# A change to a kernel

A Trainium2 kernel in Tile for eight cores. Each change is traced through the code before it is run; then its result is given, and at the end why.

## The inputs

From the reference program:

~~~python
D_MODEL = 1024
BATCH = 1
SEQ = 512
DEPTH = 2
N_MIXERS = 2
N_RET_LAYERS = (DEPTH + 1) // 2
N_DIFF_LAYERS = DEPTH // 2
RMS_EPS = 1e-6
RET_HEADS = 4
RET_DK = D_MODEL // RET_HEADS
RET_DV = 2 * RET_DK
RET_CHUNK = 128
ROPE_BASE = 10000.0
RET_IN = 2 * RET_HEADS * RET_DK + 2 * RET_HEADS * RET_DV
DIFF_HEADS = 8
DIFF_DH = D_MODEL // (2 * DIFF_HEADS)
DIFF_DV = 2 * DIFF_DH
DIFF_IN = 4 * DIFF_HEADS * DIFF_DH + DIFF_HEADS * DIFF_DV
Q_BLOCK = 128
NEG_BIG = -1e30
REL_BUCKETS = 32
REL_MAX_EXACT = REL_BUCKETS // 2
REL_MAX_DIST = 128
D_FF = -(-8 * D_MODEL // (3 * 256)) * 256
kernel_name = "hybrid_retention_diffattn_sandwich"
_drawn_inputs = setup_float32
def setup_float32(seed: int = 0) -> dict:
    key = jax.random.key(0)
    ks = jax.random.split(key, 12)
    f32 = jnp.float32
    nrm = jax.random.normal
    return {
        "x": nrm(ks[0], (BATCH, SEQ, D_MODEL), f32),
        "norm_gains": 1.0 + 0.05 * nrm(ks[1], (DEPTH, 4, D_MODEL), f32),
        "ret_w_in": nrm(ks[2], (N_RET_LAYERS, D_MODEL, RET_IN), f32) * D_MODEL ** -0.5,
        "ret_w_out": nrm(ks[3], (N_RET_LAYERS, RET_HEADS * RET_DV, D_MODEL), f32)
                     * (RET_HEADS * RET_DV) ** -0.5,
        "diff_w_in": nrm(ks[4], (N_DIFF_LAYERS, D_MODEL, DIFF_IN), f32) * D_MODEL ** -0.5,
        "diff_w_out": nrm(ks[5], (N_DIFF_LAYERS, DIFF_HEADS * DIFF_DV, D_MODEL), f32)
                      * (DIFF_HEADS * DIFF_DV) ** -0.5,
        "diff_lambda": 0.1 * nrm(ks[6], (N_DIFF_LAYERS, 4, DIFF_DH), f32),
        "diff_subln": 1.0 + 0.05 * nrm(ks[7], (N_DIFF_LAYERS, DIFF_DV), f32),
        "rel_bias_table": 0.5 * nrm(ks[8], (REL_BUCKETS, DIFF_HEADS), f32),
        "ffn_w_gate": nrm(ks[9], (DEPTH, D_MODEL, D_FF), f32) * D_MODEL ** -0.5,
        "ffn_w_up": nrm(ks[10], (DEPTH, D_MODEL, D_FF), f32) * D_MODEL ** -0.5,
        "ffn_w_down": nrm(ks[11], (DEPTH, D_FF, D_MODEL), f32) * D_FF ** -0.5,
    }
def setup_float32(seed=0):
    import zlib
    import numpy as np
    out = dict(_drawn_inputs(seed))
    spreads = {}
    factors = {}
    for name, (base, spread) in spreads.items():
        noise = np.random.default_rng([zlib.crc32(name.encode()), seed]).standard_normal(out[name].shape)
        drawn = base * np.exp(spread * noise) if base else spread * noise
        out[name] = __import__('jax').numpy.asarray(drawn.astype(out[name].dtype))
    for name, factor in factors.items():
        out[name] = (out[name] * factor).astype(out[name].dtype)
    return out
def setup_inputs():
    return {k: jnp.asarray(v).astype(jnp.bfloat16) for k, v in setup_float32(0).items()}
~~~

## The kernel

This version passes the check below. Parts that the changes do not touch are left out, as marked.

~~~python
import math
import numpy as np
import ml_dtypes
import concourse.bass as bass
from concourse import mybir
from concourse.libnrt import logical_to_physical_core_id
BF = mybir.dt.bfloat16
F32 = mybir.dt.float32
AF = mybir.ActivationFunctionType
ALU = mybir.AluOpType
ET = mybir.EngineType
G = [list(range(8))]
EPS = 1e-6
COL = 0.52
def input_shard_spec():
    c = ("core_a", "core_b", "hbm")
    return {
        "ret_w_out": (None, c, None),
        "diff_w_out": (None, c, None),
        "ffn_w_gate": (None, None, c),
        "ffn_w_up": (None, None, c),
        "ffn_w_down": (None, c, None),
        "rel_bias_table": (None, c),
    }
def _tables():
    half = 128
    inv = 10000.0 ** (-np.arange(half) / half)
    pos = np.arange(512)
    ang = (pos[None, :].astype(np.float32) * inv[:, None].astype(np.float32)).astype(np.float64)
    tab = np.zeros((8, 128, 3, 512), np.float64)
    for h in range(4):
        lg = math.log1p(-(2.0 ** (-5.0 - h)))
        for s in range(2):
            sc = np.exp(lg * (pos - 256.0)) if s == 0 else np.exp(lg * (256.0 - pos)) / 16.0
            tab[2 * h + s, :, 0] = np.cos(ang) * sc
            tab[2 * h + s, :, 1] = -np.sin(ang) * sc
            tab[2 * h + s, :, 2] = np.sin(ang) * sc
    return tab.astype(ml_dtypes.bfloat16)
def _buckets():
    oh = np.zeros((32, 640), np.float32)
    mask = np.zeros((1, 640), np.float32)
    for v in range(640):
        rel = 511 - v
        if rel < 0:
            mask[0, v] = -1e30
            continue
        if rel < 16:
            bk = rel
        else:
            x = np.float32(np.log(np.float32(rel) / np.float32(16)))
            bk = 16 + int(np.float32(x / np.float32(math.log(8.0))) * np.float32(16))
            bk = min(bk, 31)
        oh[bk, v] = 1.0
    return oh.astype(ml_dtypes.bfloat16), mask.astype(ml_dtypes.bfloat16)
class _Op:
    __slots__ = ("eng", "dur", "fn", "preds", "succs", "idx", "bytes", "pre", "post", "end", "inst", "npred", "early", "lab", "st", "dma",
                 "deferred", "gate", "vbs", "alts", "branch")
class _VBank:
    def __init__(self, name):
        self.name, self.users, self.real, self.left, self.last, self.readers = name, 0, None, 0, 0.0, {}
class _PV:
    def __init__(self, vb, ap, chain):
        self.vb, self.t, self.chain = vb, ap, chain
    tensor = property(lambda s: s.vb)
    ap = property(lambda s: s.t.ap)
    offset = property(lambda s: s.t.offset)
    dtype = property(lambda s: s.t.dtype)
    shape = property(lambda s: s.t.shape)
    def _do(self, f):
        return _PV(self.vb, f(self.t), self.chain + [f])
    def __getitem__(self, k):
        return self._do(lambda a: a[k])
    def rearrange(self, pat, **kw):
        return self._do(lambda a: a.rearrange(pat, **kw))
    def bitcast(self, d):
        return self._do(lambda a: a.bitcast(d))
    def unsqueeze(self, n):
        return self._do(lambda a: a.unsqueeze(n))
    def to_broadcast(self, sh):
        return self._do(lambda a: a.to_broadcast(sh))
    def resolve(self):
        a = self.vb.real[:]
        for f in self.chain:
            a = f(a)
        return a
def _res(v):
    return v.resolve() if isinstance(v, _PV) else v
class _Recorder:
    def __init__(self, banks):
        self.ops = []
        self.hist = {}
        self.bank = {}
        self.lab = ""
        self.banks = banks
        self.vbs = []
    def psum(self):
        vb = _VBank(f"ps_v{len(self.vbs)}")
        self.vbs.append(vb)
        return _PV(vb, self.banks[0][:], [])
    @staticmethod
    def region(ap):
        nm = ap.tensor.name
        if isinstance(ap, _PV):
            return nm, 0, 128, 0, 1 << 20
# ... lines 105 to 107 left out
            off = int(ap.offset)
        except Exception:
            return nm, 0, 128, 0, 1 << 40
        if not dims or dims[0][0] == 0:
            return nm, 0, 128, 0, 1 << 40
        ps, pn = dims[0]
        p0, f0 = divmod(off, ps)
        ext = sum((n - 1) * st for st, n in dims[1:]) + 1
        return nm, p0, p0 + pn, f0 * esz, (f0 + ext) * esz
    def add(self, eng, dur, fn, reads, writes, nbytes=0, pre=0.0, post=0.0, deferred=False):
        op = _Op()
        op.eng, op.dur, op.fn, op.bytes, op.pre, op.post = eng, dur, fn, nbytes, pre, post
        op.preds, op.succs, op.idx, op.inst = set(), [], len(self.ops), None
        op.early = 0.0
        op.alts = [(eng, dur, fn)]
        op.branch = False
        op.deferred, op.gate = deferred, []
        op.lab = self.lab
        op.vbs = {v.vb for v in [*reads, *writes] if isinstance(v, _PV)}
        for vb in op.vbs:
            vb.users += 1
        writes = [ap for ap in writes if not ap.tensor.name.startswith("junk")]
        for w, aps in ((False, reads), (True, writes)):
            for ap in aps:
                nm, p0, p1, f0, f1 = self.region(ap)
                h = self.hist.setdefault(nm, [])
                for e in h:
                    if (w or e[4]) and e[0] < p1 and p0 < e[1] and e[2] < f1 and f0 < e[3] and e[5] != op.idx:
                        op.preds.add(e[5])
        for w, aps in ((False, reads), (True, writes)):
            for ap in aps:
                nm, p0, p1, f0, f1 = self.region(ap)
                h = self.hist[nm]
                if w:
                    h[:] = [e for e in h if not (p0 <= e[0] and e[1] <= p1 and f0 <= e[2] and e[3] <= f1)]
                h.append((p0, p1, f0, f1, w, op.idx))
        if eng == "PE":
            nm = writes[0].tensor.name
            if nm in self.bank:
                op.preds.add(self.bank[nm])
            self.bank[nm] = op.idx
        self.ops.append(op)
        return op
    def schedule(self, plan_loads):
        ops = self.ops
        for vb in self.vbs:
            vb.left, vb.real, vb.last, vb.readers = vb.users, None, 0.0, {}
        pool = [(0.0, i) for i in range(len(self.banks))]
        for o in ops:
            o.succs, o.early = [], 0.0
        for o in ops:
            preds = o.preds | {g.idx for g in o.gate}
            o.npred = len(preds)
            for p in preds:
                ops[p].succs.append(o.idx)
        queue = [o.idx for o in ops if o.eng == "SP"]
        free, dma, sent = {}, 0.0, []
        ready = [o for o in ops if not o.npred]
        order = []
        while ready:
            best = None
            for o in ready:
# ... lines 170 to 186 left out
                if best is None or key < best[0]:
                    best = (key, o, est, new, alt)
            _, o, est, new, (o.eng, o.dur, o.fn) = best
            gap = est - free.get("PE", 0.0)
            if o.eng == "PE" and order and gap > 0.45 and pool and free.get("PE", 0.0) > 0:
                bank = min(pool)
                t0 = max(free["PE"], bank[0] + 0.17)
                cols = int(0.6 * (est - t0) / 0.53e-3) // 64 * 64
                while cols >= 64:
# ... lines 196 to 202 left out
            if o.eng == "SP":
                queue.pop(0)
            end = est + o.dur
            free[o.eng] = end
            if o.bytes:
                if plan_loads and o.deferred:
                    free[o.eng] = est
                    end = 0.0
                else:
                    o.dma = (max(dma, end + o.pre), max(dma, end + o.pre) + o.bytes / 335e3)
                    dma = o.dma[1]
                    end = dma + o.post
                if o.eng == "POOL":
                    sent.append(end)
            o.st, o.end = est, end
            for vb in o.vbs:
                vb.left -= 1
                if o.eng != "PE":
                    vb.readers[o.eng] = end
                vb.last = max(vb.last, end)
                if not vb.left:
                    pool.append((vb.last, vb.no))
            order.append(o)
            for k in o.succs:
                q = ops[k]
                if o in q.gate:
                    q.early = max(q.early, o.end + 0.1)
                else:
                    q.early = max(q.early, end + (0.1 if o.bytes else _LAT.get((o.eng, q.eng), 0.08 if o.eng == "POOL" else 0.17)))
                q.npred -= 1
                if not q.npred:
                    ready.append(q)
        assert sum(isinstance(o, _Op) for o in order) == len(ops)
        return order
    def place_loads(self):
        self.schedule(True)
        ops = self.ops
        sends = sorted((o for o in ops if o.bytes and not o.deferred), key=lambda o: o.dma)
        gaps = []
        for u, v in zip(sends, sends[1:] + [None]):
            if v is None or v.dma[0] > u.dma[1] + 0.2:
                gaps.append([u.dma[1], v.dma[0] if v is not None else 1e9, u])
        g = 0
        for o in ops:
            if not o.deferred:
                continue
            need = o.bytes / 335e3
# ... lines 250 to 252 left out
            gaps[g][0] += need
            if u.eng == "POOL":
                o.gate = [max((ops[p] for p in u.preds if ops[p].eng in ("ACT", "DVE")), key=lambda z: z.end)]
    def emit(self, fill):
        self.place_loads()
        for o in self.schedule(False):
            if not isinstance(o, _Op):
                fill(self.banks[o[0]], o[1])
                continue
            o.inst = o.fn(o)
def _cost(name, meth, outs, reads, ptr, accum):
    n = max(math.prod(v.shape[1:]) for v in [*outs, *reads])
    if name == "PE":
        n = math.prod(outs[0].shape[1:])
        return 0.27 if reads[0].dtype == F32 else max(n * 0.53e-3, 0.026)
    wide = [v for v in [*reads, outs[0]] if math.prod(v.shape[1:]) > 1] or [outs[0]]
    psum = any(isinstance(v, _PV) for v in wide)
    f32 = any(v.dtype == F32 for v in wide)
# ... lines 271 to 281 left out
_LAT = {("PE", "PE"): 0.0, ("DVE", "DVE"): 0.127, ("ACT", "ACT"): 0.15, ("ACT", "PE"): 0.18, ("DVE", "PE"): 0.162, ("ACT", "DVE"): 0.152,
        ("DVE", "ACT"): 0.128, ("DVE", "POOL"): 0.155, ("PE", "ACT"): 0.197, ("PE", "DVE"): 0.196}
class _Eng:
    def __init__(self, rec, *engines):
        self.rec, self.engines = rec, engines
    def record(self, variants):
        alts = []
# ... lines 289 to 298 left out
        op = self.rec.add(*alts[0], reads, outs)
        op.alts = alts
        return op
    def __getattr__(self, meth):
        def call(*a, **k):
            return self.record([(name, real, meth, a, k) for name, real in self.engines])
        return call
    def copy_scaled(self, out, in_, scale=1.0):
        (an, ar), (vn, vr) = self.engines
        act = (an, ar, "activation", (out, in_, AF.Copy), {"scale": scale})
        if isinstance(scale, float) and scale == 1.0:
            dve = (vn, vr, "tensor_copy", (), {"out": out, "in_": in_})
        else:
            dve = (vn, vr, "tensor_scalar", (), {"out": out, "in0": in_, "scalar1": scale, "scalar2": None, "op0": ALU.mult})
        return self.record([dve, act])
class _Stream:
    def __init__(self, idx, g0, nb):
        self.i, self.g0, self.nb = idx, g0, nb
        self.n0, self.N = 128 * g0, 128 * nb
        self.C = 128 * nb
        self.Q = 1024 // self.C
        self.J = nb
        self.blocks = range(g0, g0 + nb)
SPLIT = (1, 1, 1, 1)
def kernel(tc, ins, outs):
    nc = tc.nc
    bf = ml_dtypes.bfloat16
    streams = []
    for nb in SPLIT:
        streams.append(_Stream(len(streams), sum(SPLIT[:len(streams)]), nb))
    kinds = sorted(set(SPLIT))
    where = {g: (st, g - st.g0) for st in streams for g in st.blocks}
    p = np.arange(128)
    t_rope = nc.inline_tensor(_tables(), name="t_rope")
    t_id = nc.inline_tensor(np.eye(128).astype(bf), name="t_id")
    t_bones = {nb: nc.inline_tensor(((p[:, None] % (16 * nb) == p[None, :] % (16 * nb)) / 1024).astype(bf), name=f"t_bones{nb}") for nb in kinds}
    t_sel = {nb: nc.inline_tensor((np.arange(8 // nb)[:, None] == p[None, :] // (16 * nb)).astype(bf), name=f"t_sel{nb}") for nb in kinds}
    t_tri = nc.inline_tensor((p[:, None] <= p[None, :]).astype(bf), name="t_tri")
    oh, mk = _buckets()
    t_oh = nc.inline_tensor(oh, name="t_oh")
    t_mk = nc.inline_tensor(mk, name="t_mk")
    scratch = nc.dram_tensor("bias_scratch", [128, 640], F32)
    pid = nc.sync.partition_id()
    x_in, gains, rwi, dwi = ins["x"], ins["norm_gains"], ins["ret_w_in"], ins["diff_w_in"]
    out = outs[0]
    lam_init = 0.8 - 0.6 * math.exp(-0.3)
    with tc.sbuf_pool(name="sb", bufs=1) as sb, tc.psum_pool(name="ps", bufs=1) as pp:
        def T(name, shape, dt=BF):
            return sb.tile(shape, dt, name=name)
        junk_a, junk_v = T("junk_a", [128, 1024]), T("junk_v", [128, 1024])
        scratch_tiles = {}
        def U(st, tag, shape, dt=BF, n=1):
            key = (tag, st.i)
            if key not in scratch_tiles:
                scratch_tiles[key] = [0, [sb.tile(shape, dt, name=f"{tag}_{st.i}_{i}") for i in range(n)]]
            e = scratch_tiles[key]
            e[0] += 1
            return e[1][(e[0] - 1) % n]
        rec = _Recorder([pp.tile([128, 512], F32, name=f"ps{i}") for i in range(8)])
        dve, act, pool = ("DVE", nc.vector), ("ACT", nc.scalar), ("POOL", nc.gpsimd)
        V, S, P, E = _Eng(rec, dve), _Eng(rec, act), _Eng(rec, pool), _Eng(rec, ("PE", nc.tensor))
        VS, VP = _Eng(rec, act, dve), _Eng(rec, dve, pool)
        def PS(dt=F32, shape=(128, 512)):
            ap = rec.psum()
            if dt == BF:
                ap = ap.bitcast(BF)
            ap = ap[0:shape[0], 0:math.prod(shape[1:])]
            if len(shape) == 3:
                ap = ap.rearrange("p (a b) -> p a b", b=shape[2])
            return ap
        def ld(out, in_, deferred=False, eng="SP", dur=0.4):
            def go(op):
                r = (nc.sync if eng == "SP" else nc.scalar).dma_start(out=out, in_=in_)
                for o in op.gate:
                    tc.add_manual_dep(r.ins, o.inst.ins.name,
                                      mybir.DependencyInfo(mybir.DependencyClass.Sync, mybir.DependencyReason.DATA), reason="load behind an exchange")
                return r
            small = out.shape[-1] * (4 if out.dtype == F32 else 2) < 512
            n = math.prod(out.shape) * (4 if out.dtype == F32 else 2) * (2 if small else 1)
            return rec.add(eng, dur, go, [in_] if in_.tensor.name.startswith(("bias_scratch", "h0", "wqk")) else [], [out],
                           nbytes=n, pre=0.65, post=0.95, deferred=deferred)
        x_own = [T(f"xo{st.i}", [128, st.C]) for st in streams]
        g_all = {nb: T(f"g_all{nb}", [128, 8, 128 * nb]) for nb in kinds}
        sel = {nb: T(f"sel{nb}", [8 // nb, 128]) for nb in kinds}
        bones = {nb: T(f"bones{nb}", [128, 128]) for nb in kinds}
        ident = T("ident", [128, 128])
        tri = T("tri", [128, 128])
        ones = T("ones", [128, 1])
        eps, t_sq = T("eps", [128, 1], F32), T("t_sq", [128, 1], F32)
        mhalf = T("mhalf", [128, 4], F32)
        g0r = T("g0r", [8, 128])
        xt = [T(f"xt{g}", [128, 1024]) for g in range(4)]
        wqk = T("wqk", [128, 8, 256])
        rope = T("rope", [128, 3, 512])
        wv = T("wv", [128, 8, 256])
        wg = T("wg", [128, 8, 256])
        wo = T("wo", [128, 2, 1024])
        fg = [T(f"fg{l}", [128, 8, 384]) for l in range(2)]
        fu = [T(f"fu{l}", [128, 8, 384]) for l in range(2)]
        fd = [T(f"fd{l}", [128, 3, 1024]) for l in range(2)]
        fd1 = fd[1][:].rearrange("p k n -> p (k n)")
        g_raw = {2: fd1[0:4, 0:2048].rearrange("p (i c) -> p i c", i=8), 1: fd1[0:8, 2048:3072].rearrange("p (i c) -> p i c", i=8)}
        dw = T("dw", [128, 8, 3, 128])
        dwo = T("dwo", [128, 1024])
        lam = T("lam", [128, 256])
        subg = T("subg", [128, 1])
        rtab = T("rtab", [32, 1])
        ohs = T("ohs", [32, 640])
        flat_qk = wqk[:].rearrange("p k n -> p (k n)")
        mks = flat_qk[0:1, 1280:1920]
        def wview(w):
            return w.rearrange("(k p) n -> p k n", p=128)
        def load_x(st):
            for g in st.blocks:
                if g == 0:
                    for c, e in ((0, "SP"), (512, "ACT")):
                        ld(eng=e, out=xt[0][:, c:c + 512], in_=x_in[0, 0:128, c:c + 512])
                else:
                    ld(eng="ACT" if g == 1 else "SP", out=xt[g][:], in_=x_in[0, 128 * g:128 * g + 128, :])
        def load_own(st):
            rows = x_in[0, st.n0:st.n0 + st.N].rearrange("(b r t) c -> b r t c", b=st.nb, t=16)[:, bass.ds(pid, 1)]
            if st.nb == 1:
                ld(out=x_own[st.i][:], in_=rows.rearrange("b r t (q c) -> q (b r t) c", q=8))
            else:
                for q in range(st.Q):
                    n = 16 * st.nb
                    ld(out=x_own[st.i][n * q:n * q + n, :], in_=rows[:, :, :, st.C * q:st.C * q + st.C])
        def load_rope(a, b):
            ld(out=rope[:, :, a:b], in_=t_rope[bass.ds(pid, 1), :, :, a:b].rearrange("s p a n -> (s p) a n"))
        load_x(streams[0])
        load_x(streams[1])
        ld(eng="ACT", out=g0r[:], in_=gains[0, 0].rearrange("(k p) -> k p", p=128))
        ld(out=ident[:], in_=t_id[:, :])
        ld(out=wqk[:], in_=wview(rwi[0])[:, :, bass.ds((pid // 2) * 256 + (pid % 2) * 1024, 256)], dur=1.3)
        ld(out=wv[:], in_=wview(rwi[0])[:, :, bass.ds(pid * 256 + 2048, 256)])
        load_rope(0, 128)
        ld(out=wg[:], in_=wview(rwi[0])[:, :, bass.ds(pid * 256 + 4096, 256)])
        load_x(streams[2])
        load_rope(128, 512)
        ld(out=tri[:], in_=t_tri[:, :])
        load_x(streams[3])
        ld(out=wo[:], in_=wview(ins["ret_w_out"][0]))
# ... lines 441 to 444 left out
        for st in streams:
            load_own(st)
        def load_gu(l):
            for k in range(2):
                for w, nm in ((fg, "ffn_w_gate"), (fu, "ffn_w_up")):
                    ld(out=w[l][:, 4 * k:4 * k + 4, 0:352], in_=ins[nm][l].rearrange("(k p) n -> p k n", p=128)[:, 4 * k:4 * k + 4, :], deferred=True)
        def load_down(l):
            for k in range(2):
                ld(out=fd[l][:, k, :], in_=ins["ffn_w_down"][l, 128 * k:128 * k + 128], deferred=True)
            ld(out=fd[l][0:96, 2, :], in_=ins["ffn_w_down"][l, 256:352], deferred=True)
        def load_diff_in():
            for s in range(3):
                for k in range(2):
                    ld(out=dw[:, 4 * k:4 * k + 4, s, :], in_=wview(dwi[0])[:, 4 * k:4 * k + 4, bass.ds(pid * 128 + s * 1024, 128)], deferred=True)
        def load_diff_rest():
            ld(out=rtab[:], in_=ins["rel_bias_table"][:, :], deferred=True)
            ld(out=ohs[:], in_=t_oh[:, :], deferred=True)
            ld(out=mks, in_=t_mk[:, :], deferred=True)
            ld(out=lam[:], in_=ins["diff_lambda"][0].rearrange("a b -> (a b)").unsqueeze(0).to_broadcast([128, 256]), deferred=True)
            ld(out=subg[:], in_=ins["diff_subln"][0].unsqueeze(1), deferred=True)
            ld(out=dwo[:], in_=ins["diff_w_out"][0], deferred=True)
        for l in range(2):
            for w in (fg[l], fu[l]):
# ... lines 468 to 471 left out
        V.memset(mhalf[:], -0.5)
        hT, rcv, h0, qk = [], [], [], []
        for st in streams:
            a = [[T(f"hT{st.i}{k}{j}{e}", [128, 8, st.nb, st.Q // 2, 16]) for j in range(st.J) for e in range(2)] for k in range(2)]
            hT.append([a[0], a[1], a[0]])
            h0.append(T(f"h0{st.i}", [128, 8, st.N]))
            rcv.append([T(f"rcv{st.i}{k}", [128, 8, st.C + 2 * (k == 0)]) for k in range(2)] * 2)
            qk.append(T(f"qk{st.i}", [128, 2, 2, st.N]))
        fin = h0
        shared = [t[:] for st in streams for t in (*(u for k in hT[st.i][:2] for u in k), *rcv[st.i][:2], fin[st.i], qk[st.i])]
        free_cols = [[wv, 0], [wg, 0]]
        hnat = []
        for st in sorted(streams, key=lambda z: -z.nb):
            e = next(z for z in free_cols if z[1] + 8 * st.N <= 2048)
            hnat.append((st.i, e[0][:].rearrange("p k n -> p (k n)")[:, e[1]:e[1] + 8 * st.N]))
            e[1] += 8 * st.N
        hnat = dict(hnat)
        vS = T("vS", [128, 4, 256])
        dq = T("dq", [128, 512])
        dk = T("dk", [128, 512])
        dv = T("dv", [128, 4, 128])
        bt = T("bt", [128, 512], F32)
        lamn = T("lamn", [128, 1], F32)
        subf = T("subf", [128, 1], F32)
        xs = list(x_own)
        sx = [None] * len(streams)
        g0t = T("g0t", [128, 8], F32)
        with tc.collective(replica_groups=G, shared_outs=shared, sems=80) as cc:
            sems = iter(cc.sems)
            def send(dst, src, pat, how="repeat", **kw):
                def go(_):
                    s = next(sems)
                    i = cc.remote_dma_broadcast_einops(dst, src, remote_sem=s, **{how: pat}, **kw)
                    cc.wait_inc(s, i, acquire=[dst])
                rec.add("POOL", 0.1, go, [src], [dst], nbytes=2 * math.prod(dst.shape), pre=0.3, post=0.15)
            def swap_qk(dst, src):
                def go(_):
                    s = next(sems)
                    for arm in tc.SwitchCoreId([ET.Pool], n=128):
                        me = arm.logical % 8
                        base = arm.logical - me
                        tr = []
                        for to, mask in ((me, 0x00ff), (me ^ 1, 0xff00)):
                            ph = logical_to_physical_core_id(base + to, arm.node_id_4)
                            tr.append(bass.RemoteDMATransfer(dma_engine_mask=mask, src=src,
                                                             dst=bass.Dst(dst[:, me % 2], rid=arm.pa.rid, pnc=ph % 8, write_sem=s.sem)))
                        cc.remote_dma_fused(tr)
                    cc.wait_inc(s, 16, acquire=[dst])
                rec.add("POOL", 0.4, go, [src], [dst], nbytes=2 * math.prod(dst.shape), pre=0.3, post=0.7).branch = True
            def rsqrt(out, x):
                P.tensor_tensor(out=out, in0=x, in1=mhalf[:, 0:x.shape[-1]], op=ALU.pow)
            def square(x, out):
                n = x.shape[-1]
                VS.record([("ACT", nc.scalar, "activation", (junk_a[:, 0:n], x, AF.Square), {"accum_out": out}),
                           ("DVE", nc.vector, "tensor_tensor_reduce", (), dict(out=junk_v[:, 0:n], in0=x, in1=x, scale=1.0, scalar=0.0,
                                                                                op0=ALU.mult, op1=ALU.add, accum_out=out))])
            def first_norm(st):
                if st.i == 0:
# ... lines 530 to 532 left out
                for b, g in enumerate(st.blocks):
                    ss = T(f"p0s{g}", [128, 2], F32)
                    rs = T(f"p0r{g}", [128, 1], F32)
                    if g == 0:
                        for i in range(2):
                            square(xt[g][:, 512 * i:512 * i + 512], ss[:, i:i + 1])
                        V.scalar_tensor_tensor(out=ss[:, 0:1], in0=ss[:, 0:1], scalar=1024 * EPS, in1=ss[:, 1:2], op0=ALU.add, op1=ALU.add)
                    else:
                        square(xt[g][:], ss[:, 1:2])
                        V.tensor_scalar(out=ss[:, 0:1], in0=ss[:, 1:2], scalar1=1024 * EPS, scalar2=None, op0=ALU.add)
                    rsqrt(rs[:], ss[:, 0:1])
                    dn = U(st, "dnorm", [128, 128])
                    VP.tensor_scalar(out=dn[:], in0=ident[:], scalar1=rs[:], scalar2=32.0, op0=ALU.mult, op1=ALU.mult)
                    t0 = slice(128 * b, 128 * b + 128)
                    for c0, c1 in ((0, 4), (5, 8), (4, 5)):
# ... lines 548 to 555 left out
            def spread_gains():
                for nb in kinds:
                    per = 4 // nb
                    for i in range(0, 8, per):
                        pg = PS()
                        E.matmul(pg, sel[nb][:], g_raw[nb][:, i:i + per, :], start=True, stop=True)
                        VS.copy_scaled(out=g_all[nb][:, i:i + per, :], in_=pg.rearrange("p (i c) -> p i c", i=per))
            def square_sum(st):
                s = U(st, "sx", [128, 1], F32)
                S.activation(junk_a[:, 0:st.C], x_own[st.i][:], AF.Square, accum_out=s[:])
                sx[st.i] = s
            def post(st, k, g_post, g_pre, diags=None):
                last = k == 3
                C = st.C
                x = xs[st.i]
                ga = g_all[st.nb]
                if diags is None and k != 2 and not (last and st is streams[-1]):
# ... lines 573 to 575 left out
                    M = U(st, "sum1", [128, C], F32)
                    V.tensor_tensor(out=M[:], in0=part[:, 0, 0:C], in1=part[:, 1, 0:C], op=ALU.add)
                    M = M[:]
                else:
                    M = PS()[:, 0:C]
# ... lines 581 to 594 left out
                def spread(a, b):
                    V.tensor_copy(out=hl[:, 0, a:b], in_=s4[:, a:b])
                    V.tensor_tensor(out=hl[:, 1, a:b], in0=s4[:, a:b], in1=hl[:, 0, a:b], op=ALU.subtract)
                    for i in range(2):
                        E.matmul(pt[:, a:b], bones[st.nb][:], hl[:, i, a:b], start=i == 0, stop=i == 1)
# ... lines 600 to 623 left out
                V.tensor_scalar(out=rr[:, 1:2], in0=t4[:, 3:4], scalar1=rr[:, 0:1], scalar2=t4[:, 2:3], op0=ALU.mult, op1=ALU.add)
                V.tensor_scalar(out=rr[:, 2:3], in0=rr[:, 1:2], scalar1=rr[:, 0:1], scalar2=mean_sq, op0=ALU.mult, op1=ALU.add)
                sx[st.i] = rr[:, 2:3]
                rsqrt(rr[:, 3:4], rr[:, 2:3])
                V.scalar_tensor_tensor(out=xn[:], in0=u[:], scalar=rr[:, 0:1], in1=x[:], op0=ALU.mult, op1=ALU.add)
                hn = U(st, "nrm_h", [128, C])
                V.scalar_tensor_tensor(out=hn[:], in0=xn[:], scalar=rr[:, 3:4], in1=ga[:, g_pre, :], op0=ALU.mult, op1=ALU.mult)
                for j in range(st.J):
                    pt = PS(BF, (128, 128))
# ... lines 633 to 637 left out
                    for e in range(2):
                        send(hT[st.i][k][2 * j + e][:].rearrange("p r b q t -> p r (b q t)"), ht[:, e].rearrange("p b q t -> p (b q t)"), "R p f -> S p R f")
            def order(st):
                return [ch for j in range(st.J) for ch in range(j, 8, st.J)]
            def hch(st, k, ch):
                if k == 0:
                    return h0[st.i][:, ch, :].rearrange("p (b r t) -> p b r t", b=st.nb, r=8)
                q, j = divmod(ch, st.J)
                e, q = divmod(q, st.Q // 2)
                return hT[st.i][k - 1][2 * j + e][:, :, :, q, :].rearrange("p r b t -> p b r t")
            def natural(st, k):
                hn = hnat[st.i].rearrange("p (j b q n) -> p j b q n", j=st.J, b=st.nb, q=st.Q)
                for j in range(st.J):
                    for b in range(st.nb):
                        for e in range(2):
                            h = st.Q // 2
                            VP.tensor_copy(out=hn[:, j, b, h * e:h * e + h].rearrange("p q (r t) -> p r q t", r=8), in_=hT[st.i][k - 1][2 * j + e][:, :, b])
                return lambda ch, b: hn[:, ch % st.J, b, ch // st.J, :]
            def v3(st, ap):
                return ap.rearrange("p (b r t) -> p b r t", b=st.nb, r=8)
            def project(st, k, ps, w_fn):
                o = order(st)
                for ch in o:
                    E.matmul(v3(st, ps), w_fn(ch), hch(st, k, ch), start=ch == o[0], stop=ch == o[-1])
            def project_out(st, k, lhs_list, rhs_fn, scale, part):
                C, Q = st.C, st.Q
                w = C + 2 * (k == 0)
                for dh in range(2):
                    for b in range(st.nb):
                        po = PS()
                        for i, (lt, m) in enumerate(lhs_list):
                            E.matmul(po, lt[:, 128 * b:128 * b + 128], rhs_fn(i, m, dh), start=i == 0, stop=i == len(lhs_list) - 1)
                        dst = part[:, Q // 2 * dh:Q // 2 * (dh + 1), b, 0:C]
                        src = po.rearrange("p (q c) -> p q c", q=Q // 2)
                        VS.copy_scaled(dst, src, scale if isinstance(scale, float) else scale[:, b:b + 1])
                    send(rcv[st.i][k][64 * dh:64 * dh + 64, :, 0:w], part[:, Q // 2 * dh:Q // 2 * (dh + 1), :, 0:w].rearrange("p q b c -> p (q b) c"),
                         "R (S t) j c -> S (j t) R c", "rearrange")
            def new_part(st):
                return U(st, "part", [128, st.Q, st.nb, st.C + 2])
            def retention(st):
                k = 0
                n0, N = st.n0, st.N
                pq = PS(F32, (128, 2, N))
                for c in range(2):
                    project(st, k, pq[:, c, :], lambda ch: wqk[:, ch, 128 * c:128 * c + 128])
                xr = U(st, "xr", [128, 2, N])
                VS.copy_scaled(xr[:], pq)
                t1 = U(st, "t1", [128, 2, N])
                t2 = U(st, "t2", [128, 2, N])
                own = U(st, "qkown", [128, 2, N])
                for c in range(2):
                    V.tensor_tensor(out=t1[:, c, :], in0=xr[:, c, :], in1=rope[:, 0, n0:n0 + N], op=ALU.mult)
                    V.tensor_tensor(out=t2[:, c, :], in0=xr[:, 1 - c, :], in1=rope[:, 1 + c, n0:n0 + N], op=ALU.mult)
                V.tensor_tensor(out=own[:], in0=t1[:], in1=t2[:], op=ALU.add)
                swap_qk(qk[st.i][:], own[:])
                pv = PS(F32, (128, st.nb, 256))
                for b in range(st.nb):
                    for ch in range(8):
                        E.matmul(pv[:, b, :], h0[st.i][:, ch, 128 * b:128 * b + 128], wv[:, ch, :], start=ch == 0, stop=ch == 7)
                VS.copy_scaled(vS[:, st.g0:st.g0 + st.nb, :], pv)
                pg = PS(F32, (128, 2, N))
                for c in range(2):
                    project(st, k, pg[:, c, :], lambda ch: wg[:, ch, 128 * c:128 * c + 128])
                th = U(st, "th", [128, 2, N])
                sg = U(st, "sg", [128, 2, N])
                S.activation(th[:], pg, AF.Tanh, scale=0.5)
                V.scalar_tensor_tensor(out=sg[:], in0=th[:], scalar=1.0, in1=pg, op0=ALU.add, op1=ALU.mult)
                nk = st.g0 + st.nb
                s_t = T(f"st{st.i}", [128, nk, N])
                per = 4 // st.nb
                for m0 in range(0, nk, per):
                    ms = range(m0, min(m0 + per, nk))
                    psn = PS(F32, (128, per, N))
                    for m in ms:
                        kt, kb = where[m]
                        lo = max(m - st.g0, 0) * 128
                        for c in range(2):
                            E.matmul(psn[:, m - m0, lo:N], qk[kt.i][:, 1, c, 128 * kb:128 * kb + 128], qk[st.i][:, 0, c, lo:N], start=c == 0, stop=c == 1)
# ... lines 716 to 718 left out
                    for m in ms:
                        if m < st.g0:
                            continue
                        lo = (m - st.g0) * 128
                        V.tensor_tensor(out=s_t[:, m, lo:lo + 128], in0=psn[:, m - m0, lo:lo + 128], in1=tri[:], op=ALU.mult)
                        if lo + 128 < N:
                            VS.copy_scaled(s_t[:, m, lo + 128:N], psn[:, m - m0, lo + 128:N])
                py = PS(F32, (128, 2, N))
                for c in range(2):
                    for m in range(nk):
                        lo = max(m - st.g0, 0) * 128
                        E.matmul(py[:, c, lo:N], vS[:, m, 128 * c:128 * c + 128], s_t[:, m, lo:N], start=m == 0, stop=m == nk - 1)
                yg = U(st, "yg", [128, 2, N])
# ... lines 732 to 750 left out
                for h in range(4):
                    VP.tensor_scalar(out=dg[:, h, :], in0=ident[:], scalar1=r[:, h:h + 1], scalar2=math.sqrt(512) / 2, op0=ALU.mult, op1=ALU.mult)
                post(st, 0, 1, 2, dg)
            def ffn(st, l, k, g_post, g_pre):
                N = st.N
                aT = U(st, "aT", [128, 3, N])
                per = min(2 if k == 3 and st is streams[-1] else 4, 512 // N)
                for c0 in range(0, 3, per):
                    n = min(per, 3 - c0)
# ... lines 760 to 764 left out
                    tanh = S.activation(th, ps[0], AF.Tanh, scale=0.5)
                    if k == 3 and st is streams[-1] and c0 + n == 3:
                        load = S.activation(t_sq[:], eps[:], AF.Sqrt)
                        load.preds.add(tanh.idx)
                        load.dur = 1.4
                    V.scalar_tensor_tensor(out=th, in0=th, scalar=1.0, in1=ps[0], op0=ALU.add, op1=ALU.mult)
                    V.tensor_tensor(out=aT[:, c0:c0 + n, :], in0=th, in1=ps[1], op=ALU.mult)
                lhs = [(aT[:, ci, :], 128) for ci in range(3)]
                project_out(st, k, lhs, lambda i, m, dh: fd[l][:m, i, 512 * dh:512 * dh + 512], 0.5, new_part(st))
                post(st, k, g_post, g_pre)
            def setup_diff():
                prod = T("lprod", [128, 2, 64], F32)
                dots = T("ldots", [128, 2], F32)
                le = T("lexp", [128, 2], F32)
                ldf = T("ldif", [128, 1], F32)
                lv = lam[:].rearrange("p (a b c) -> p a b c", a=2, b=2)
                V.tensor_tensor(out=prod[:], in0=lv[:, :, 0, :], in1=lv[:, :, 1, :], op=ALU.mult)
                V.reduce_sum(out=dots[:], in_=prod[:], axis=mybir.AxisListType.X)
                S.activation(le[:], dots[:], AF.Exp)
                V.tensor_tensor(out=ldf[:], in0=le[:, 1:2], in1=le[:, 0:1], op=ALU.subtract)
                V.tensor_scalar(out=lamn[:], in0=ldf[:], scalar1=-lam_init, scalar2=None, op0=ALU.add)
                V.tensor_scalar(out=subf[:], in0=subg[:], scalar1=math.sqrt(128) * (1.0 - lam_init), scalar2=None, op0=ALU.mult)
                bv = flat_qk[0:1, 0:1280].bitcast(F32)
                for a, b in ((0, 512), (512, 640)):
                    pb = PS()
                    E.matmul(pb[0:1, 0:b - a], rtab[:], ohs[:, a:b], start=True, stop=True)
                    V.tensor_tensor(out=bv[:, a:b], in0=pb[0:1, 0:b - a], in1=mks[:, a:b], op=ALU.add)
                ld(out=scratch[:, :], in_=bv[0:1, :].unsqueeze(1).to_broadcast([1, 128, 640]))
                skew = scratch[:, :].copy()
                ld(out=bt[:], in_=bass.AP(skew.tensor, 127, [[639, 128], [1, 512]]))
            def diff(st):
                k = 2
                n0, N = st.n0, st.N
                pq = PS(F32, (128, 2, N))
                for s in range(2):
                    project(st, k, pq[:, s, :], lambda ch: dw[:, ch, s, :])
                VS.copy_scaled(dq[:, n0:n0 + N], pq[:, 0, :], 0.125)
                VS.copy_scaled(dk[:, n0:n0 + N], pq[:, 1, :])
                Ps, dgs = [], []
                for g in st.blocks:
                    w = 128 * (g + 1)
                    mx = T(f"mx{g}", [128, 2], F32)
                    sm = T(f"sm{g}", [128, 2], F32)
                    pb = xt[g][:].rearrange("p (i n) -> p i n", i=2)
                    for i in range(2):
                        pS = PS()
                        E.matmul(pS[:, 0:w], dq[64 * i:64 * i + 64, 128 * g:128 * g + 128], dk[64 * i:64 * i + 64, 0:w], start=True, stop=True)
                        lg = U(st, "lg", [128, 128 * (st.g0 + st.nb)], F32, n=2)[:, 0:w]
                        V.tensor_tensor_reduce(out=lg, in0=pS[:, 0:w], in1=bt[:, 384 - 128 * g:512], scale=-1.0, scalar=3e38,
                                               op0=ALU.add, op1=ALU.min, accum_out=mx[:, i:i + 1])
                        S.activation(pb[:, i, 0:w], lg, AF.Exp, scale=-1.0, bias=mx[:, i:i + 1], accum_out=sm[:, i:i + 1])
                    rc = T(f"rc{g}", [128, 2], F32)
                    dg = U(st, "ddg", [128, 2, 128], n=st.nb)
                    for i in range(2):
                        V.reciprocal(out=rc[:, i:i + 1], in_=sm[:, i:i + 1])
                    VP.tensor_scalar(out=dg[:, 0, :], in0=ident[:], scalar1=rc[:, 0:1], scalar2=None, op0=ALU.mult)
                    VP.tensor_scalar(out=dg[:, 1, :], in0=ident[:], scalar1=rc[:, 1:2], scalar2=lamn[:], op0=ALU.mult, op1=ALU.mult)
                    Ps.append(pb)
                    dgs.append(dg)
                hblk = natural(st, k)
                pv = PS(F32, (128, st.nb, 128))
                for b in range(st.nb):
                    for ch in range(8):
                        E.matmul(pv[:, b, :], hblk(ch, b), dw[:, ch, 2, :], start=ch == 0, stop=ch == 7)
                VS.copy_scaled(dv[:, st.g0:st.g0 + st.nb, :], pv)
                aTs = []
                for b, g in enumerate(st.blocks):
                    pa = PS(F32, (128, 4, 128))
                    for kb in range(g + 1):
                        for i in range(2):
                            E.matmul(pa[:, kb, :], Ps[b][:, i, 128 * kb:128 * kb + 128], dgs[b][:, i, :], start=i == 0, stop=i == 1)
                    at = U(st, "at", [128, 4, 128], n=st.nb)
                    VS.copy_scaled(at[:, 0:g + 1, :], pa[:, 0:g + 1, :])
                    aTs.append(at)
                po = PS(F32, (128, N))
                for b, g in enumerate(st.blocks):
                    for kb in range(g + 1):
                        E.matmul(po[:, 128 * b:128 * b + 128], dv[:, kb, :], aTs[b][:, kb, :], start=kb == 0, stop=kb == g)
                oT = U(st, "oT", [128, N])
                osq = U(st, "osq", [128, N])
                V.tensor_scalar(out=oT[:], in0=po, scalar1=subf[:], scalar2=None, op0=ALU.mult)
                S.activation(osq[:], po, AF.Square)
                pss = PS()
                for b in range(st.nb):
                    E.matmul(pss[:, b:b + 1], osq[:, 128 * b:128 * b + 128], ones[:], start=True, stop=True)
                r = U(st, "dr", [128, st.nb], F32)
                V.tensor_scalar(out=r[:], in0=pss[:, 0:st.nb], scalar1=128 * EPS, scalar2=None, op0=ALU.add)
                rsqrt(r[:], r[:])
                project_out(st, k, [(oT[:], 128)], lambda i, m, dh: dwo[:, 512 * dh:512 * dh + 512], r, new_part(st))
                post(st, k, 5, 6)
            def finish(st):
                src = xs[st.i]
                f = fin[st.i]
                send(f[:].rearrange("p a n -> p (a n)").rearrange("p (k c) -> p k c", c=st.C), src[:], "R (k t) f -> S (R t) k f", sizes={"t": 16})
                if st.nb == 1:
                    ld(out=out[0, st.n0:st.n0 + 128, :], in_=f[:].rearrange("p a n -> p (a n)"))
                    return
                for b, g in enumerate(st.blocks):
                    ld(out=out[0, 128 * g:128 * g + 128, :].rearrange("p (q c) -> p q c", q=st.Q),
                       in_=f[:].rearrange("p (q b) c -> p b q c", b=st.nb)[:, b])
# ... lines 865 to 907 left out
~~~

## The check

Each version is built for the chip and then run in the instruction-level simulator with its race detector on. The run must end, and the outputs must be finite and agree with the reference within bounds. A version can fail by a data race, a semaphore race, a deadlock, NaN or inf, wrong values, a read of memory that it has not written, or a refusal by the build. The simulator fills memory that was never written with NaN and refuses most reads of bytes that still belong to an earlier tile. Tile gives a tile its slot at its first write; tiles of one tag take their slots in the order in which the code first writes them, while other ready work may be reordered; a deadlock over slots is found when the kernel is built.

## Change 1, to the kernel above

~~~diff
--- before.py
+++ after.py
@@ -27,14 +27,13 @@
     inv = 10000.0 ** (-np.arange(half) / half)
     pos = np.arange(512)
     ang = (pos[None, :].astype(np.float32) * inv[:, None].astype(np.float32)).astype(np.float64)
-    tab = np.zeros((8, 128, 3, 512), np.float64)
+    tab = np.zeros((8, 128, 2, 512), np.float64)
     for h in range(4):
         lg = math.log1p(-(2.0 ** (-5.0 - h)))
         for s in range(2):
             sc = np.exp(lg * (pos - 256.0)) if s == 0 else np.exp(lg * (256.0 - pos)) / 16.0
             tab[2 * h + s, :, 0] = np.cos(ang) * sc
-            tab[2 * h + s, :, 1] = -np.sin(ang) * sc
-            tab[2 * h + s, :, 2] = np.sin(ang) * sc
+            tab[2 * h + s, :, 1] = np.sin(ang) * sc
     return tab.astype(ml_dtypes.bfloat16)
 def _buckets():
     oh = np.zeros((32, 640), np.float32)
@@ -54,7 +53,7 @@
     return oh.astype(ml_dtypes.bfloat16), mask.astype(ml_dtypes.bfloat16)
 class _Op:
     __slots__ = ("eng", "dur", "fn", "preds", "succs", "idx", "bytes", "pre", "post", "end", "inst", "npred", "early", "lab", "st", "dma",
-                 "deferred", "gate", "vbs", "alts", "branch")
+                 "deferred", "gate", "vbs", "alts", "branch", "after")
 class _VBank:
     def __init__(self, name):
         self.name, self.users, self.real, self.left, self.last, self.readers = name, 0, None, 0, 0.0, {}
@@ -120,7 +119,7 @@
         op.preds, op.succs, op.idx, op.inst = set(), [], len(self.ops), None
         op.early = 0.0
         op.alts = [(eng, dur, fn)]
-        op.branch = False
+        op.branch, op.after = False, None
         op.deferred, op.gate = deferred, []
         op.lab = self.lab
         op.vbs = {v.vb for v in [*reads, *writes] if isinstance(v, _PV)}
@@ -225,7 +224,9 @@
             order.append(o)
             for k in o.succs:
                 q = ops[k]
-                if o in q.gate:
+                if q.after is o:
+                    q.early = max(q.early, o.st + o.dur)
+                elif o in q.gate:
                     q.early = max(q.early, o.end + 0.1)
                 else:
                     q.early = max(q.early, end + (0.1 if o.bytes else _LAT.get((o.eng, q.eng), 0.08 if o.eng == "POOL" else 0.17)))
@@ -337,7 +338,7 @@
     oh, mk = _buckets()
     t_oh = nc.inline_tensor(oh, name="t_oh")
     t_mk = nc.inline_tensor(mk, name="t_mk")
-    scratch = nc.dram_tensor("bias_scratch", [128, 640], F32)
+    scratch = nc.dram_tensor("bias_scratch", [1, 640], F32)
     pid = nc.sync.partition_id()
     x_in, gains, rwi, dwi = ins["x"], ins["norm_gains"], ins["ret_w_in"], ins["diff_w_in"]
     out = outs[0]
@@ -389,7 +390,7 @@
         g0r = T("g0r", [8, 128])
         xt = [T(f"xt{g}", [128, 1024]) for g in range(4)]
         wqk = T("wqk", [128, 8, 256])
-        rope = T("rope", [128, 3, 512])
+        rope = T("rope", [128, 2, 512])
         wv = T("wv", [128, 8, 256])
         wg = T("wg", [128, 8, 256])
         wo = T("wo", [128, 2, 1024])
@@ -498,12 +499,18 @@
         g0t = T("g0t", [128, 8], F32)
         with tc.collective(replica_groups=G, shared_outs=shared, sems=80) as cc:
             sems = iter(cc.sems)
-            def send(dst, src, pat, how="repeat", **kw):
+            def send(dst, src, pat, how="repeat", first=None, second=None, **kw):
                 def go(_):
-                    s = next(sems)
+                    part = first if first is not None else second if second is not None else []
+                    s = part[0] if second is not None else next(sems)
                     i = cc.remote_dma_broadcast_einops(dst, src, remote_sem=s, **{how: pat}, **kw)
-                    cc.wait_inc(s, i, acquire=[dst])
-                rec.add("POOL", 0.1, go, [src], [dst], nbytes=2 * math.prod(dst.shape), pre=0.3, post=0.15)
+                    if first is not None:
+                        first.extend((s, i, dst))
+                    elif second is not None:
+                        cc.wait_inc(s, i + part[1], acquire=[part[2], dst])
+                    else:
+                        cc.wait_inc(s, i, acquire=[dst])
+                return rec.add("POOL", 0.1, go, [src], [dst], nbytes=2 * math.prod(dst.shape), pre=0.3, post=0.15)
             def swap_qk(dst, src):
                 def go(_):
                     s = next(sems)
@@ -662,6 +669,7 @@
             def project_out(st, k, lhs_list, rhs_fn, scale, part):
                 C, Q = st.C, st.Q
                 w = C + 2 * (k == 0)
+                link, one = [], None
                 for dh in range(2):
                     for b in range(st.nb):
                         po = PS()
@@ -670,8 +678,12 @@
                         dst = part[:, Q // 2 * dh:Q // 2 * (dh + 1), b, 0:C]
                         src = po.rearrange("p (q c) -> p q c", q=Q // 2)
                         VS.copy_scaled(dst, src, scale if isinstance(scale, float) else scale[:, b:b + 1])
-                    send(rcv[st.i][k][64 * dh:64 * dh + 64, :, 0:w], part[:, Q // 2 * dh:Q // 2 * (dh + 1), :, 0:w].rearrange("p q b c -> p (q b) c"),
-                         "R (S t) j c -> S (j t) R c", "rearrange")
+                    op = send(rcv[st.i][k][64 * dh:64 * dh + 64, :, 0:w], part[:, Q // 2 * dh:Q // 2 * (dh + 1), :, 0:w].rearrange("p q b c -> p (q b) c"),
+                              "R (S t) j c -> S (j t) R c", "rearrange", **({"second": link} if dh else {"first": link}))
+                    if dh:
+                        op.preds.add(one.idx)
+                        op.after = one
+                    one = op
             def new_part(st):
                 return U(st, "part", [128, st.Q, st.nb, st.C + 2])
             def retention(st):
@@ -687,8 +699,8 @@
                 own = U(st, "qkown", [128, 2, N])
                 for c in range(2):
                     V.tensor_tensor(out=t1[:, c, :], in0=xr[:, c, :], in1=rope[:, 0, n0:n0 + N], op=ALU.mult)
-                    V.tensor_tensor(out=t2[:, c, :], in0=xr[:, 1 - c, :], in1=rope[:, 1 + c, n0:n0 + N], op=ALU.mult)
-                V.tensor_tensor(out=own[:], in0=t1[:], in1=t2[:], op=ALU.add)
+                    V.tensor_tensor(out=t2[:, c, :], in0=xr[:, 1 - c, :], in1=rope[:, 1, n0:n0 + N], op=ALU.mult)
+                    V.tensor_tensor(out=own[:, c, :], in0=t1[:, c, :], in1=t2[:, c, :], op=(ALU.subtract, ALU.add)[c])
                 swap_qk(qk[st.i][:], own[:])
                 pv = PS(F32, (128, st.nb, 256))
                 for b in range(st.nb):
@@ -789,9 +801,9 @@
                     pb = PS()
                     E.matmul(pb[0:1, 0:b - a], rtab[:], ohs[:, a:b], start=True, stop=True)
                     V.tensor_tensor(out=bv[:, a:b], in0=pb[0:1, 0:b - a], in1=mks[:, a:b], op=ALU.add)
-                ld(out=scratch[:, :], in_=bv[0:1, :].unsqueeze(1).to_broadcast([1, 128, 640]))
+                ld(out=scratch[:, :], in_=bv[0:1, :])
                 skew = scratch[:, :].copy()
-                ld(out=bt[:], in_=bass.AP(skew.tensor, 127, [[639, 128], [1, 512]]))
+                ld(out=bt[:], in_=bass.AP(skew.tensor, 127, [[-1, 128], [1, 512]]))
             def diff(st):
                 k = 2
                 n0, N = st.n0, st.N
~~~

### Trace

1. The hunks in order.
 - `_tables`: plane count 3 to 2, the `-np.sin` plane removed; `t_rope` becomes [8,128,2,512].
 - `_Op.__slots__` and `add`: new field `after`, set to None.
 - `schedule`: a successor whose `after` is the finished op gets the earliest time `o.st + o.dur`.
 - `scratch`: DRAM shape [128,640] to [1,640].
 - `rope`: SBUF tile [128,3,512] to [128,2,512].
 - `send`: arguments `first` and `second`, so that two sends share a semaphore and one wait; it now returns the op.
 - `project_out`: the `dh` 0 and `dh` 1 sends are linked through `link`, `one`, `preds` and `after`.
 - `retention`: plane index 1 for both `c`; `own` written per `c` with subtract or add.
 - `setup_diff`: one row stored to DRAM; the skewed load uses partition step -1.

2. Rope values. Before, c=0 gave xr0·cos + xr1·(-sin), and c=1 gave xr1·cos + xr0·sin. Now c=0 computes `t1[:, 0] - t2[:, 0]` with t2 = xr1·sin, and `(ALU.subtract, ALU.add)[0]` is subtract, in0 minus in1. c=1 adds. Rounding to bf16 is symmetric in sign, so the result matches the old bits. The scale `sc` is in both planes as before.

3. Rope bytes. Does any printed read still index plane 2? `rope[:, 0, ...]` and `rope[:, 1, ...]` are the only reads in `retention`. `load_rope` slices `[:, :, :, a:b]`, giving [1,128,2,b-a] rearranged to [128,2,b-a], which matches `rope[:, :, a:b]`. Loads 0:128 and 128:512 cover all columns before use. The tile shrinks by 1 KiB per partition.

4. `own` in two writes. `swap_qk(qk[st.i][:], own[:])` reads all of `own`. The recorder compares regions, so the swap gets both adds as predecessors, and each add follows its own `t1` and `t2` slices. Every input is in SBUF at partition 0, bf16, legal on VectorE.

5. Scheduler field. Can `q.after is o` fail on an unset slot? `add` runs `op.branch, op.after = False, None` for every op, and `project_out` sets it later, before `emit`. The edge itself is in `preds`, so `npred` counts it and the second send cannot be emitted before the first. `o.st` is assigned before the successor loop. Only the estimate changes: the second send may be placed once the first has been issued instead of landed. `place_loads` filters `u.preds` to ACT and DVE, so the added POOL predecessor cannot become a gate, and the copies into `part` still supply a candidate.

6. Python flow of the pair. `link` is one list per `project_out` call. For `dh`=0 the call passes `first=link`; `first is not None` holds for the empty list, so `part` is `link`, `second` is None and `s = next(sems)`. Then `first.extend((s, i, dst))`. For `dh`=1, `part = second`, the same list, now holding three items, and `s = part[0]`. `go` is called only in `emit`, where order follows the predecessor edge; the planning pass does not call it. The interleaving of four streams cannot mix pairs because `link` is local.

7. Semaphore value. Each core broadcasts two halves to all cores with the same `s`. `i` is used exactly where `swap_qk` passes the literal 16, so it is a count. The only wait is `cc.wait_inc(s, i + part[1], ...)`. Suppose one half contributes n: the wait is for 2n. Could increments of the second half stand in for missing ones of the first? No: the total of both halves is 2n, so the wait passes only when every increment of both has arrived. No intermediate wait at n exists, which is the case the Trainium skill warns of in its DMA page for two transfers sharing a semaphore. Fewer semaphores are taken than before, so 80 suffices.

8. Who reads the first half before the combined wait? The visible reads are `part[:, 0, 0:C]` and `part[:, 1, 0:C]` in `post`, over all 128 partitions. These overlap both 64-partition destinations, so recorder edges run from both sends. The other read lines of `post` are left out and are not guessed at. `post` is recorded after `project_out`, and `acquire=[part[2], dst]` names both destinations at the wait.

9. Lost wait. The removed one is the first half's, formerly before the second send. Does the second send need it? It writes partitions 64 to 127 of `rcv` and reads the other half of `part`; nothing in it consumes received data. A core that has issued its first half issues its second on local data alone, so no cycle arises. Reuse of `rcv` at k+2 still lies behind the `hT` exchange of the step between, which every peer sends after reading its `rcv`.

10. Bias store. `bv[0:1, :]` is [1,640] F32 over `flat_qk` columns 0:1280; the destination is [1,640] F32. The source tensor's name starts with `wqk`, so the load records the read, after the two bias adds (0:512 and 512:640), which cover all 640.

11. Skewed load. Old address 127 + 639p + n is row p, column 127 - p + n. New address is 127 - p + n. For p=0, n=0..511: 127..638. For p=64: 63..574. For p=127: 0..511. All lie in 0..639, and every row formerly held the same data, so `bt` is unchanged.

12. Does `region` keep the edge with step -1? If the partly omitted lines only form `dims` and the element size, `divmod(127, -1)` is (-127, 0), so p0=-127 and p1=1, bytes 0 to 2048. The store's region is p0=0, p1=1, bytes 0 to 2560. Test: 0 < 1, -127 < 1, 0 < 2048, 0 < 2560; they overlap and the edge stands. Should the tensor report failure instead, the fallback covers everything.

13. Legality of a negative first step on the DRAM side: the dimension is not an SBUF partition dimension, the last dim is contiguous, and the source may overlap itself. The Trainium skill lets a DMA source repeat elements and does not say that a negative DRAM step is refused. Whether the builder's own DRAM tracking handles it is not visible; that is the remaining uncertainty.

14. Weighing. Rope arithmetic, pair ordering, the combined count and the skew addresses all agree. The riskiest new access is the load with `[[-1, 128], [1, 512]]`, closed on values by the range 0..638 and in the recorder by the overlap at partition 0. The shared semaphore closes through its single wait at the full sum. The forecast is a pass.

Verdict before the run: it passes the check (chance of passing: 84 in 100).

### Result

The version was refused by the build.

~~~text
ValueError: I-1585: neuron-cc cannot compile the DMA traced at kernel.py:441. Its source access pattern on bias_scratch is [[-1, 128], [1, 512]] ([step, count] in elements, after Bass reshaped it to match the other side), starting at element 127. Dim 0 has a step of -1, and only a later dim may step backwards through DRAM. Issue one DMA for each step of dim 0, or copy in forward order and reorder afterwards (a matmul with a flipped identity reverses the partitions of finite values).
~~~

## Trying a fix

The message refuses the DMA whose source on `bias_scratch` is `[[-1, 128], [1, 512]]` from element 127: dim 0 may not step backwards through DRAM. The line is the load `ld(out=bt[:], in_=bass.AP(skew.tensor, 127, [[-1, 128], [1, 512]]))`. With one stored row, `bt` row p must start at column 127 - p, so its partition dimension has to descend. The old layout climbed by 639 through 128 copies. A repair can read rows forwards, G[r, n] = row[r + n], and then give bt[p] = G[127 - p]. A flipped-identity matmul does this and keeps the one-row store; restoring 128 rows would undo it. Each bias is one bf16 table entry, or -1e30 in bf16, so a bf16 row and product keep every value.

~~~diff
--- before.py
+++ after.py
@@ -339,5 +339,6 @@
     t_oh = nc.inline_tensor(oh, name="t_oh")
     t_mk = nc.inline_tensor(mk, name="t_mk")
-    scratch = nc.dram_tensor("bias_scratch", [1, 640], F32)
+    t_flip = nc.inline_tensor((p[:, None] + p[None, :] == 127).astype(bf), name="t_flip")
+    scratch = nc.dram_tensor("bias_scratch", [1, 640], BF)
     pid = nc.sync.partition_id()
     x_in, gains, rwi, dwi = ins["x"], ins["norm_gains"], ins["ret_w_in"], ins["diff_w_in"]
@@ -408,4 +409,5 @@
         flat_qk = wqk[:].rearrange("p k n -> p (k n)")
         mks = flat_qk[0:1, 1280:1920]
+        flip = flat_qk[:, 1920:2048]
         def wview(w):
             return w.rearrange("(k p) n -> p k n", p=128)
@@ -462,4 +464,5 @@
             ld(out=ohs[:], in_=t_oh[:, :], deferred=True)
             ld(out=mks, in_=t_mk[:, :], deferred=True)
+            ld(out=flip, in_=t_flip[:, :], deferred=True)
             ld(out=lam[:], in_=ins["diff_lambda"][0].rearrange("a b -> (a b)").unsqueeze(0).to_broadcast([128, 256]), deferred=True)
             ld(out=subg[:], in_=ins["diff_subln"][0].unsqueeze(1), deferred=True)
@@ -797,5 +800,5 @@
                 V.tensor_scalar(out=lamn[:], in0=ldf[:], scalar1=-lam_init, scalar2=None, op0=ALU.add)
                 V.tensor_scalar(out=subf[:], in0=subg[:], scalar1=math.sqrt(128) * (1.0 - lam_init), scalar2=None, op0=ALU.mult)
-                bv = flat_qk[0:1, 0:1280].bitcast(F32)
+                bv = flat_qk[0:1, 0:640]
                 for a, b in ((0, 512), (512, 640)):
                     pb = PS()
@@ -804,5 +807,9 @@
                 ld(out=scratch[:, :], in_=bv[0:1, :])
                 skew = scratch[:, :].copy()
-                ld(out=bt[:], in_=bass.AP(skew.tensor, 127, [[-1, 128], [1, 512]]))
+                fwd = flat_qk[:, 640:1152]
+                ld(out=fwd, in_=bass.AP(skew.tensor, 0, [[1, 128], [1, 512]]))
+                pf = PS()
+                E.matmul(pf, flip, fwd, start=True, stop=True)
+                VS.copy_scaled(bt[:], pf)
             def diff(st):
                 k = 2
~~~

Both steps of the load are now positive and its addresses run from 0 to 638 inside the 640 stored. The matmul sends row 127 - p to p, giving column 127 - p + n. Columns 0:640, 640:1152, 1280:1920 and 1920:2048 of `flat_qk` are disjoint, so no tile is added. The risks are `wqk` being read later in left-out code, the extra deferred load, and a fault in the paired sends that the refusal hid; a pass is more likely. Chance of passing: 77 in 100.

The patched version passed the check.

The run confirms that the build accepts the forward load and that the outputs stay within bounds; the patched version was not run on a chip. It cures the fault and keeps the one-row store, the two-plane rope and the paired sends. It gives up the F32 bias row and adds a deferred load, a matmul and a PSUM copy. That left-out lines read no `wqk` rows later was assumed. No other printed place has the slip.

## Why change 1 failed

The rule that decides is the message's own: neuron-cc cannot compile a DMA whose DRAM pattern steps backwards in dim 0, and only a later dim may do so. It concerns the sign of the step, not the bounds; every address lay inside the row. Before the change, 128 stored copies of the row turned the backward skew into a forward step of 639, which protected this load.

On a chip. The build refuses this version, so no program exists and nothing reaches a chip.

The trace in hindsight. Step 13 failed. It took up the right access, a "negative first step on the DRAM side", and closed it with "does not say that a negative DRAM step is refused": not having read of a refusal served as permission. It reasoned from repeated source elements, which is a different property. The printed code gave a sign: the old lines spent a [128,640] buffer and 128 copies of one row to have a step of 639 in place of -1, which should have raised the weight of a refusal. Step 14 then forecast a pass from the address range and the recorder's overlap, neither of which bears on whether the build accepts the step's sign.

Step 12's arithmetic holds for the branch it assumes, but ordering never came into play.

Step 7 argues from a wait that needs the sum. More exactly, `cc.wait_inc` executes nothing here and only declares a count: each half is a push, the sum of both counts is declared on one semaphore, and this core's later accesses of the acquired buffers wait for it. Step 9's "lost wait" therefore never held the second send. The patched version keeps the shared semaphore and passed with it.

To carry over. When a change gives a DMA a hand-built DRAM access pattern, check the sign of dim 0's step as well as the address range: the build refuses a DMA whose DRAM pattern, after Bass has reshaped it to match the other side, steps backwards in dim 0.
